# A change to a kernel

A Trainium2 kernel in raw Bass. Each change is traced through the code before it is run; then its result is given, and at the end why.

## The inputs

From the reference program:

~~~python
D_MODEL = 2048
BATCH = 1
SEQ = 256
DEPTH = 1
DEC_BATCH = 8
DEC_SEQ = 1
PAST_LEN = 2048
PAGE_SIZE = 128
A_GROUPS = 8
A_GROUP_DIM = D_MODEL // 16
A_WIDTH = A_GROUPS * A_GROUP_DIM
CHUNK = 128
B_HEADS = 8
B_HEAD_K = 128
B_HEAD_V = D_MODEL // 16
B_KW = B_HEADS * B_HEAD_K
B_VW = B_HEADS * B_HEAD_V
HGRN_CHUNK = 64
N_EXPERTS = 16
N_EXPERT_GROUPS = 4
EXPERTS_PER_GROUP = N_EXPERTS // N_EXPERT_GROUPS
TOP_K = 2
D_FF = D_MODEL // 2
ALPHA = (2.0 * DEPTH) ** 0.25
BETA = (8.0 * DEPTH) ** -0.25
LN_EPS = 1e-5
IN_COLS = 2 * A_WIDTH + 2 * B_KW + 2 * B_VW + 2 * D_MODEL
kernel_name = "hybrid_sgu_hgrn2_grouped_moe_deepnorm_step"
_drawn_inputs = setup_inputs
def setup_inputs(seed: int = 0) -> dict:
    key = jax.random.key(seed)
    ks = jax.random.split(key, 24)
    f32 = jnp.float32
    def nrm(k, shape, scale):
        return scale * jax.random.normal(k, shape, f32)
    return {
        "x_prompt": nrm(ks[0], (BATCH, SEQ, D_MODEL), 1.0),
        "x_sample": nrm(ks[1], (DEC_BATCH, DEC_SEQ, D_MODEL), 1.0),
        "state_hgrn": nrm(ks[2], (DEPTH, DEC_BATCH, B_HEADS, B_HEAD_K, B_HEAD_V), 0.5),
        "w_in": nrm(ks[3], (DEPTH, D_MODEL, IN_COLS), D_MODEL ** -0.5),
        "sgu_ln_g": 1.0 + nrm(ks[4], (DEPTH, A_WIDTH), 0.02),
        "sgu_ln_b": nrm(ks[5], (DEPTH, A_WIDTH), 0.02),
        "w_s": nrm(ks[6], (DEPTH, A_GROUPS, CHUNK, CHUNK), CHUNK ** -0.5),
        "b_s": 1.0 + nrm(ks[7], (DEPTH, A_GROUPS, CHUNK), 0.1),
        "lb_logits": nrm(ks[8], (DEPTH, B_KW), 0.5),
        "hgrn_norm_g": 1.0 + nrm(ks[9], (DEPTH, B_VW), 0.02),
        "w_out_a": nrm(ks[10], (DEPTH, A_WIDTH, D_MODEL), BETA * A_WIDTH ** -0.5),
        "w_out_b": nrm(ks[11], (DEPTH, B_VW, D_MODEL), BETA * B_VW ** -0.5),
        "w_o": nrm(ks[12], (DEPTH, D_MODEL, D_MODEL), BETA * D_MODEL ** -0.5),
        "ln1_g": 1.0 + nrm(ks[13], (DEPTH, D_MODEL), 0.02),
        "ln1_b": nrm(ks[14], (DEPTH, D_MODEL), 0.02),
        "router_w": nrm(ks[15], (D_MODEL, N_EXPERTS), D_MODEL ** -0.5),
        "router_b": nrm(ks[16], (N_EXPERTS,), 0.01),
        "w_gate": nrm(ks[17], (DEPTH, N_EXPERTS, D_MODEL, D_FF), D_MODEL ** -0.5),
        "w_up": nrm(ks[18], (DEPTH, N_EXPERTS, D_MODEL, D_FF), D_MODEL ** -0.5),
        "w_down": nrm(ks[19], (DEPTH, N_EXPERTS, D_FF, D_MODEL), BETA * D_FF ** -0.5),
        "ln2_g": 1.0 + nrm(ks[20], (DEPTH, D_MODEL), 0.02),
        "ln2_b": nrm(ks[21], (DEPTH, D_MODEL), 0.02),
    }
def setup_inputs(seed=0):
    import zlib
    import numpy as np
    out = dict(_drawn_inputs(seed))
    spreads = {}
    factors = {'sgu_ln_g': 22.142,
     'sgu_ln_b': 21.312,
     'hgrn_norm_g': 23.339,
     'ln2_g': 23.55,
     'ln2_b': 22.71,
     'router_b': 2.805,
     'b_s': 4.107}
    for name, (base, spread) in spreads.items():
        noise = np.random.default_rng([zlib.crc32(name.encode()), seed]).standard_normal(out[name].shape)
        drawn = base * np.exp(spread * noise) if base else spread * noise
        out[name] = __import__('jax').numpy.asarray(drawn.astype(out[name].dtype))
    for name, factor in factors.items():
        out[name] = (out[name] * factor).astype(out[name].dtype)
    return out
~~~

## The kernel

This version passes the check below. Parts that the changes do not touch are left out, as marked.

~~~python
from contextlib import ExitStack
import numpy as np
import concourse.bass as bass
from concourse import mybir
F32 = mybir.dt.float32
F32R = mybir.dt.float32r
I32 = mybir.dt.int32
ALU = mybir.AluOpType
ACT = mybir.ActivationFunctionType
AX = mybir.AxisListType
P = 128
D = 2048
NP_ = 256
NS = 8
T = NP_ + NS
KD = D // P
H = 8
W = H * P
FF = D // 2
E = 16
# ... lines 21 to 24 left out
NOVP = NOV // 2
NPAIR = E // 2
# ... lines 27 to 33 left out
N_IN = 80
# ... lines 35 to 38 left out
UNITS = 24
W_FREE = 8
LEVELS = 8
N_SC = 9
# ... lines 43 to 55 left out
def build(nc, x_t, w_in, ws_t, w00, b_s, lng, lnb, lbl, normg, state, woa, wob, wo, ln1g, ln1b, rw, rb,
          wg, wu, wd, ln2g, ln2b, y, st_p, st_s, v_s):
    with ExitStack() as ctx:
        def sem(name):
            return ctx.enter_context(nc.semaphore(name))
# ... lines 61 to 70 left out
        low, low_b = place("ring_low", [P, 4, SLOT])
        low_end, _ = place("low_end", [P, 2 * HT - SLOT])
        high, high_b = place("ring_high", [P, 4, SLOT])
        xt, xt_b = place("xt", [P, KD, T])
        reg_uv, uv_b = place("reg_uv", [P, 3 * HT])
        reg_pk, pk_b = place("reg_pk", [P, 2 * HT])
# ... lines 77 to 82 stand in the diff
        w_lo = parts("w_lo", [P, 4, QW], low_b)
        w_hi01 = parts("w_hi01", [P, 2, QW], low_b + 4 * 4 * QW)
        w_hi2 = parts("w_hi2", [P, QW], high_b + 4 * 13312)
        w_hi = [w_hi01[:, 0, :], w_hi01[:, 1, :], w_hi2[:, :]]
        w_early = [parts(f"w_early{a}", [P, QW], qg_b + 4 * a * HT) for a in range(2)]
        def hi_of(q):
# ... lines 89 to 146 left out
        ln2p = high[:, 0, :].rearrange("p (a c) -> p a c", c=D)
        ln2q = high[:, 1, 0:1024].rearrange("p (a c) -> p a c", c=512)
        acc = reg_qg[:, 0:2 * D].rearrange("p (a c) -> p a c", c=D)
        xtf = xt[:, :, :].rearrange("p k t -> p (k t)")
        hid = xtf[:, 0:512]
        hid_out = hid.rearrange("s (b w f) -> s b w f", b=2, w=2)
        def by_two(bank):
            return bank.rearrange("s (b f w) -> s b w f", b=2, w=2)
        hidt = xtf[:, 512:1024].rearrange("p (j f s) -> p j f s", j=4, f=2)
        ob = xtf[:, 1024:1024 + D]
        acc_s = xtf[:, 1024 + D:1536 + D]
        pick_t = xtf[:, 1536 + D:1536 + D + 2 * P + 32]
        ident, _ = place("ident", [P, P])
        ones, _ = place("ones", [P, P])
        before = reg_qg[:, 2 * D:2 * D + P]
# ... lines 162 to 164 left out
        def take(n):
            a = at[0]
            at[0] += n
            return small[:, a:a + n]
        eps = take(1)
        lbw = take(4 * H).rearrange("p (a h) -> p a h", h=H)
        omlb = take(H)
        ngain = take(H)
        w00b = take(H)
# ... lines 174 to 180 stand in the diff
        ecol = take(E)
        b64 = take(4)
        valid = take(3)
        fqk = take(3 * H * NS).rearrange("p (a h b) -> p a h b", a=3, b=NS)
        wt_at = fqk.rearrange("p a h b -> p (a h b)")[:, 0:3 * NITEM].rearrange("p (a i) -> p a i", i=NITEM)
        sel_at = take(3 * NITEM).rearrange("p (a i) -> p a i", i=NITEM)
        plan = take(1 + NOV).bitcast(I32)
# ... lines 188 to 209 left out
        more, number, which, wtmp = (rtake(4 * E).rearrange("p (e b) -> p e b", b=4) for _ in range(4))
# ... lines 211 to 223 left out
        psum = [ctx.enter_context(nc.psum_tensor(f"bank{b}", [P, 512], F32)) for b in range(8)]
        x_in = [sem(f"x_in{q}") for q in range(4)]; side_in = sem("side_in"); par_in = sem("par_in"); ws_ready = sem("ws_ready"); ln1_in = sem("ln1_in"); router_in = sem("router_in")
        landed = [sem(f"landed{s}") for s in range(8)]
        w_used = sem("w_used")
        first_in = [sem(f"first_in{c}") for c in range(4)]; first_hi = sem("first_hi"); first_lo = sem("first_lo")
        raw_in = [sem(f"raw_in{s}") for s in range(4)]; hi_ready = sem("hi_ready"); lo_ready = sem("lo_ready")
        xh_ready = sem("xh_ready"); xl_ready = sem("xl_ready"); yh_ready = sem("yh_ready"); yl_ready = sem("yl_ready")
        m_sum = sem("m_sum"); mh_ready = sem("mh_ready"); ml_ready = sem("ml_ready"); x_again_in = sem("x_again_in")
        consts = sem("consts"); warm = sem("warm"); pool_chain = sem("pool_chain")
        gemm = sem("gemm"); act_evac = sem("act_evac"); dve_evac = sem("dve_evac")
        lb_exp = sem("lb_exp"); lb_sub = sem("lb_sub")
        f_ready = sem("f_ready"); logf = sem("logf"); k_ready = sem("k_ready")
        i_tr = sem("i_tr"); i_ev = sem("i_ev"); v_tr = sem("v_tr"); v_ev = sem("v_ev")
        lvl_exp = sem("lvl_exp"); lvl_z = sem("lvl_z"); lvl_mm = sem("lvl_mm"); lvl_cp = sem("lvl_cp"); lvl_up = sem("lvl_up")
        kf_tr = sem("kf_tr"); kf_ev = sem("kf_ev"); st_mm = sem("st_mm"); st_ev = sem("st_ev")
        ks_tr = sem("ks_tr"); ks_ev = sem("ks_ev"); s0_in = [sem(f"s0_in{a}") for a in range(4)]
        s_vd = sem("s_vd"); s_mm = sem("s_mm"); s_new = sem("s_new"); s_o = sem("s_o"); s_out = [sem(f"s_out{a}") for a in range(4)]
        o_mm = sem("o_mm"); o_ev = sem("o_ev"); vs_tr = sem("vs_tr"); sgu_mm = sem("sgu_mm"); sgu_ev = sem("sgu_ev")
        v_ln = sem("v_ln"); v_ln_var = sem("v_ln_var"); v_std = sem("v_std")
        o_sq = sem("o_sq"); n_mm = sem("n_mm"); n_std = sem("n_std"); yb_ready = sem("yb_ready")
        upper_free = sem("upper_free"); outs = sem("outs"); vs_out = sem("vs_out")
        h_tr = sem("h_tr"); h_ev = sem("h_ev"); l_var = sem("l_var"); l_std = sem("l_std"); l_inv = sem("l_inv"); l_shift = sem("l_shift"); x1_ready = sem("x1_ready"); res_mm = sem("res_mm"); res_ev = sem("res_ev")
        rw_ready = sem("rw_ready"); sums_mm = sem("sums_mm"); sums_ready = sem("sums_ready"); raw_mm = sem("raw_mm"); raw_ev = sem("raw_ev"); lg_mm = sem("lg_mm"); r_max = sem("r_max"); r_exp = sem("r_exp")
        sel_ready = sem("sel_ready"); rank_mm = sem("rank_mm"); count_mm = sem("count_mm"); plan_ready = sem("plan_ready")
        picked = sem("picked"); g_mm = sem("g_mm"); g_ev = sem("g_ev")
# ... lines 249 to 255 stand in the diff
        LEVEL_AT = [I0 + 4, V0 + 1, V0 + 5, V0 + 10, V0 + 15, V0 + 18, V0 + 21, V0 + 24]
        KFIN_AT, STATE_AT = GA0 + 2, GA0 + 4
        SAMPLE_AT = STATE_AT + 1
        O_AT = SAMPLE_AT + H + 1
        SGU_AT = O_AT + 4
        NORM_AT = SGU_AT + 4
# ... lines 262 to 265 left out
        def _(sp):
            for c in range(4):
                col = TILE_COL[0] * P
                sp.dma_start(first_raw[:, 4 * c:4 * c + 4, :], w_in[4 * P * c:4 * P * (c + 1), col:col + FIRST * P].rearrange("(k p) n -> p k n", p=P)).then_inc(first_in[c], 16)
            for q in range(FIRST, QUANTA):
                if q >= FIRST + 2:
                    sp.wait_ge(gemm, max(FIRST, tiles_done(q - 4)))
                if q < N_IN:
                    col = TILE_COL[q] * P
                    src, kk = w_in[:, col:col + P], KD
                elif q < N_IN + Q_OUT:
                    j = (q - N_IN) // 2
                    src, kk = (woa, wob)[(q - N_IN) % 2][:, 2 * P * j:2 * P * (j + 1)], H
                else:
                    j = q - N_IN - Q_OUT
                    src, kk = wo[:, P * j:P * (j + 1)], KD
                sp.dma_start(raw_of(q).rearrange("p (k n) -> p k n", k=kk),
# ... lines 283 to 289 stand in the diff
                            m = 12 * a + 4 * part + q
# ... lines 291 to 300 stand in the diff
                with sp.Fori(0, pairs) as j:
                    e0 = sp.value_load(plan[0:1, bass.ds(j * 2 + 1, 1)], min_val=0, max_val=E - 1)
                    e1 = sp.value_load(plan[0:1, bass.ds(j * 2 + 2, 1)], min_val=0, max_val=E - 1)
                    expert_pair(j + NPAIR, (e0, e1))
            sp.wait_ge(w_used, pairs * UNITS + ((NPAIR - 1) * UNITS + W_FREE + 19))
            for a, par in enumerate((ln2g, ln2b)):
                sp.dma_start(ln2p[:, a, :], par.partition_broadcast(P)).then_inc(ln2_in, 16)
# ... lines 308 to 322 stand in the diff
            def link(ins):
                n[0] += 1
                ins.then_inc(pool_chain, 1)
                pool.wait_ge(pool_chain, n[0])
            with nc.allow_non_contiguous_dma("small parameters"):
                pool.dma_start(lbw[:, 0, :], lbl).then_inc(par_in, 16)
                pool.dma_start(ngain, normg).then_inc(par_in, 16)
                pool.dma_start(w00b, w00.partition_broadcast(P)).then_inc(par_in, 16)
            link(pool.memset(ident[:, :], 0.0))
            link(pool.affine_select(out=ident[:, :], in_=ident[:, :], compare_op=ALU.not_equal, fill=1.0, base=0,
                                    pattern=[[-1, P]], channel_multiplier=1))
            pool.memset(eps, EPS)
# ... lines 335 to 364 left out
            for h in range(H):
# ... lines 366 to 376 left out
                if h == 4:
                    pool.wait_ge(v_ln, 3)
                    pool.dma_start(v_s, vtm[0:NS, 2, :]).then_inc(vs_out, 16)
# ... lines 380 to 403 left out
            pool.nop().then_inc(quarter_ready, 1)
# ... lines 405 to 409 left out
        def _(pe):
# ... lines 411 to 586 left out
            for r in range(Q_OUT):
# ... lines 588 to 591 left out
                for f in range(2):
                    cols = slice(P * f, P * f + P)
# ... lines 594 to 613 left out
            for j in range(KD):
# ... lines 615 to 620 left out
                if j == 0:
                    pe.wait_ge(gemm, N_IN + N_OUT)
                    pe.sem_inc(w_used, 5)
# ... lines 624 to 661 left out
            def unit(i, m):
                pe.wait_ge(landed[slot_of(m)], i * 48 + 16 * (m // 8 + 1))
                return ring_slot(slot_of(m))
            def gate_or_up(i, a, part, q):
                wt = unit(i, 12 * a + 4 * part + q).rearrange("p (k n) -> p k n", k=4)
# ... lines 667 to 671 left out
                mm.then_inc(w_used, 1)
            def residual(c):
# ... lines 674 to 677 left out
                for a in range(2):
                    rows = slice(32 * a, 32 * a + KD)
                    for j in range(4):
                        row = 32 * a + 4 * c + j
# ... lines 682 to 696 left out
            def pick_transposed(i, first=False):
                pe.wait_ge(weighted, i + 1)
                if not first:
                    pe.wait_ge(sc_ev, i * N_SC)
                for tt in range(3):
                    m = P if tt < 2 else 32
                    mm = pe.transpose(psum[7][:, P * tt:P * tt + m], pick[0:m, tt, :, :].rearrange("p a s -> p (a s)"), ident[0:m, 0:m])
                mm.then_inc(pick_tr, 1)
            def down(i, a, gathered_next=True):
                pe.wait_ge(hid_ready, i * 2 + (a + 1))
                if a == 0 and not gathered_next:
                    pe.wait_ge(res_ev, 4)
                if a and gathered_next:
                    pe.wait_ge(g_ev, i * 4 + 10)
                for j in range(4):
                    mm = pe.transpose(psum[6][:, P * j:P * (j + 1)], hid[:, P * j:P * (j + 1)], ident[:, :])
                mm.then_inc(hid_tr, 1)
                pe.wait_ge(hid_ev, i * 2 + (a + 1))
                pe.wait_ge(ob_act, i * 2 + (a + 1))
                pe.wait_ge(ob_dve, i * 2 + (a + 1))
                for q in range(4):
                    wt = unit(i, 12 * a + 8 + q).rearrange("p (k n) -> p k n", k=2)
                    for kk in range(2):
                        k = 2 * q + kk
                        for nn in range(4):
# ... lines 722 to 727 stand in the diff
                pe.wait_ge(pick_ev, i + 1)
                for nn in range(4):
                    mm = pe.matmul(psum[6][32 * nn:32 * nn + 32, :], pick_t[:, 2 * P:2 * P + 32], ob[:, 512 * nn:512 * nn + 512], start=True, stop=True)
                mm.then_inc(sc_mm, 1)
                for b in range(1, N_SC):
                    tt, nn = divmod(b - 1, 4)
                    if b > 1:
                        pe.wait_ge(sc_ev, i * N_SC + (b - 1))
                    pe.matmul(psum[6 + b % 2][:, :], pick_t[:, P * tt:P * tt + P], ob[:, 512 * nn:512 * nn + 512], start=True, stop=True).then_inc(sc_mm, 1)
            def pair(i, first=False, last=False):
                expert(i, 0, not first, last)
# ... lines 739 to 748 stand in the diff
                pair(i)
            pair(NPAIR - 1, last=True)
            pe.wait_ge(plan_ready, 1)
            pairs = pe.value_load(plan[0:1, 0:1], min_val=0, max_val=NOVP)
            with pe.If(pairs > 0):
                gather(NPAIR)
                with pe.Fori(0, pairs) as j:
                    pair(j + NPAIR)
            pe.wait_ge(quarter_ready, 1)
            for n in range(2):
                pe.wait_ge(s_part, n + 1)
                pe.matmul(psum[n][:, 0:1], quarter, mv[:, 2, n:n + 1], start=True, stop=True).then_inc(s_avg, 1)
        @block.scalar
        def _(act):
# ... lines 763 to 768 left out
            def hi_part(q):
                if q < QUANTA:
# ... lines 771 to 774 left out
                    act.copy(hi_of(q), raw_of(q)).then_inc(hi_ready, 1)
            for c in range(4):
                act.dma_start(raw_x[:, 4 * c:4 * c + 4, :], x_t[4 * P * c:4 * P * (c + 1), :].rearrange("(k p) t -> p k t", p=P)).then_inc(x_in[c], 16)
            for c in range(4):
                act.wait_ge(x_in[c], 16)
                act.copy(x_hi[:, 4 * c:4 * c + 4, :], raw_x[:, 4 * c:4 * c + 4, :]).then_inc(xh_ready, 1)
                act.wait_ge(first_in[c], 16)
                for q in range(FIRST):
                    act.copy(chunk(hi_of(q), c), chunk_of(first_raw, q, c)).then_inc(first_hi, 1)
# ... lines 784 to 798 left out
            for n in range(N_IN):
                name, j = evac_of[n]
                act.wait_ge(gemm, n + 1)
                src = psum[n % 4][:, 0:T]
                if name == "f":
                    act.activation(pcum[:, j, :], src, ACT.Sigmoid)
                    act.activation(kf[:, j, :], src, ACT.Sigmoid, scale=-1.0).then_inc(act_evac, 1)
                else:
# ... lines 807 to 818 left out
                    act.activation(dest[name][:, j, :], src, func[name]).then_inc(act_evac, 1)
# ... lines 820 to 836 left out
                if n == LEVEL_AT[3] + 1:
                    for tt in range(3):
                        m = P if tt < 2 else NS
                        act.wait_ge(v_ln_var, tt + 1)
                        act.activation(mv[0:m, tt, 2:3], mv[0:m, tt, 1:2], ACT.Sqrt, bias=eps[0:m, :]).then_inc(v_std, 1)
# ... lines 842 to 844 left out
                if n == NORM_AT:
                    for h in range(H):
                        act.wait_ge(n_mm, h + 1)
                        act.activation(ostd[:, h, :], psum[4 + h % 4][:, 0:T], ACT.Sqrt, bias=eps, scale=1.0 / P).then_inc(n_std, 1)
                if n == Y_AT:
                    act.wait_ge(upper_free, 1)
                    for br, src in ((0, u), (1, qf)):
                        act.copy(y_parts[:, br, 0, :, :], src).then_inc(yh_ready, 1)
            for r in range(Q_OUT):
                if r + 3 < Q_OUT + 2:
                    hi_part(N_IN + r + 3)
                if r % 2 == 1:
                    act.wait_ge(m_sum, r // 2 + 1)
                    act.copy(m_hi[:, r - 1:r + 1, :], gb[:, r - 1:r + 1, :]).then_inc(mh_ready, 1)
            for j in range(KD):
                hi_part(N_IN + Q_OUT + j + 2)
            act.activation(spare[:, 0:1], eps, ACT.Sqrt)
            act.wait_ge(raw_mm, 1)
            act.copy(lg_fm, psum[7][0:E, 0:T]).then_inc(raw_ev, 1)
            act.wait_ge(l_var, 1)
            act.activation(mv[:, :, 2], mv[:, :, 1], ACT.Sqrt, bias=eps).then_inc(l_std, 1)
            act.activation(spare[:, 1:2], eps, ACT.Exp)
# ... lines 867 to 869 left out
            for r in range(4):
                for tt in range(3):
                    m = P if tt < 2 else NS
                    out = x1[0:m, tt, 512 * r:512 * r + 512]
                    bias, scale = nm[0:m, tt:tt + 1], mv[0:m, tt, 3:4]
                    if r < 3:
                        act.activation(out, out, ACT.Identity, bias=bias, scale=scale).then_inc(x1_ready, 1)
# ... lines 877 to 906 stand in the diff
            def link(ins):
                chain[0] += 1
                ins.then_inc(dve_chain, 1)
                dve.wait_ge(dve_chain, chain[0])
            def lo_to(q_end):
                while lo_next[0] <= min(q_end, QUANTA - 1):
                    q = lo_next[0]
                    dve.wait_ge(hi_ready, q + 1 - FIRST)
                    dve.tensor_tensor(lo_of(q), raw_of(q), hi_of(q).bitcast(F32), ALU.subtract).then_inc(lo_ready, 1)
# ... lines 916 to 919 left out
            for c in range(4):
                part = slice(4 * c, 4 * c + 4)
                dve.wait_ge(xh_ready, c + 1)
                dve.tensor_tensor(x_lo[:, part, :], raw_x[:, part, :], x_hi[:, part, :].bitcast(F32), ALU.subtract).then_inc(xl_ready, 1)
                for q in range(FIRST):
                    dve.wait_ge(first_hi, FIRST * c + q + 1)
                    dve.tensor_tensor(chunk_of(lo_first, q, c), chunk_of(first_raw, q, c), chunk(hi_of(q), c).bitcast(F32), ALU.subtract).then_inc(first_lo, 1)
# ... lines 927 to 929 left out
            dve.tensor_tensor(lbw[:, 1, :], lbw[:, 0, :], lbw[:, 0, :], ALU.subtract).then_inc(lb_sub, 1)
# ... lines 931 to 935 left out
            for h in range(H):
# ... lines 937 to 939 left out
                ins = dve.tensor_scalar(kf[:, h, :], kf[:, h, :], omlb[:, h:h + 1], None, ALU.mult)
# ... lines 941 to 963 left out
            def decay(lv, n):
# ... lines 965 to 970 left out
                dve.tensor_tensor(halves(pcum, h, 1), halves(pcum, h, 1), total(pcum, h, 0), ALU.add).then_inc(lvl_up, 1)
# ... lines 972 to 991 left out
            for tt in range(3):
                m = P if tt < 2 else NS
                row = vtm[0:m, tt, :]
                for j in range(2):
                    ins = dve.bn_stats(stat[0:m, tt, j, :], row[:, 512 * j:512 * j + 512])
                link(ins)
                dve.bn_aggr(mv[0:m, tt, 0:2], stat[0:m, tt, 0:2, :].rearrange("p n s -> p (n s)")).then_inc(v_ln_var, 1)
                dve.wait_ge(v_ln_var, tt + 1)
            level_done(3, LEVEL_AT[3])
            for tt in range(3):
                lo_to(U0 - 2 + tt)
                m = P if tt < 2 else NS
                row = vtm[0:m, tt, :]
# ... lines 1005 to 1022 left out
            for r in range(2):
                ins = dve.tensor_copy(scum[:, 4 * r:4 * r + 4, 0:P], psum[4 + r][:, :].rearrange("p (h v) -> p h v", v=P))
            ins.then_inc(st_ev, 1)
            dve.wait_ge(ks_tr, 1)
            for r in range(2):
                ins = dve.tensor_copy(ks_rows[0:NS, 512 * r:512 * r + 512], psum[6 + r][0:NS, :])
            ins.then_inc(ks_ev, 1)
            for h in range(H):
# ... lines 1031 to 1039 left out
                for r in range(2):
                    ins = dve.tensor_tensor(s0b[a][:, 4 * r:4 * r + 4, :], s0b[a][:, 4 * r:4 * r + 4, :],
# ... lines 1042 to 1064 left out
            for h in range(H):
                ins = dve.scalar_tensor_tensor(out=qf[:, h, :], in0=qf[:, h, :], scalar=ngain[:, h:h + 1], in1=gf[:, h, :],
                                               op0=ALU.mult, op1=ALU.mult)
            for r in range(4):
# ... lines 1069 to 1071 left out
                ins = dve.reciprocal(ostd[:, two, :], ostd[:, two, :])
# ... lines 1073 to 1092 left out
            for r in range(Q_OUT):
                if r == SUMS_AT:
                    dve.wait_ge(router_in, 16 * 4)
                    for a, out in enumerate((rwg, rwb)):
                        ins = dve.tensor_tensor(out, rw_fm, ln1_fm[:, a, :].unsqueeze(2).broadcast_to([P, KD, E]), ALU.mult)
                    ins.then_inc(rw_ready, 1)
                if r == SUMS_AT + 2:
                    dve.wait_ge(sums_mm, 1)
                    for a, out in enumerate((wsum, bsum)):
                        ins = dve.tensor_reduce(out.unsqueeze(2), psum[7][:, KD * E * a:KD * E * (a + 1)].rearrange("p (k e) -> p e k", e=E), AX.X, ALU.add)
                    link(ins)
                    dve.tensor_tensor(bsum, bsum, rbw, ALU.add).then_inc(sums_ready, 1)
                for f in range(2):
# ... lines 1106 to 1108 left out
                    if r % 2 == 0:
                        ins = dve.tensor_tensor(ga[:, j, :], ga[:, j, :], psum[n % 4][:, 0:T], ALU.mult)
# ... lines 1111 to 1126 left out
            def last_stats(half):
                for tt in range(3):
                    m = P if tt < 2 else NS
                    dve.wait_ge(h_tr, 9 + 3 * half + tt + 1)
                    ins = dve.bn_stats(stat[0:m, tt, 3 + half, :], psum[4 + tt][0:m, 256 * half:256 * half + 256])
                return ins
            for j in range(KD):
# ... lines 1134 to 1141 left out
                dve.scalar_tensor_tensor(out=xt[:, j, :], in0=xt[:, j, :], scalar=ALPHA, in1=psum[n % 4][:, 0:T],
                                         op0=ALU.mult, op1=ALU.add).then_inc(dve_evac, 1)
# ... lines 1144 to 1150 left out
            for tt in range(3):
                m = P if tt < 2 else NS
                ins = dve.bn_aggr(mv[0:m, tt, 0:2], stat[0:m, tt, :, :].rearrange("p n s -> p (n s)"))
            ins.then_inc(l_var, 1)
            dve.wait_ge(l_std, 1)
            dve.reciprocal(mv[:, :, 3], mv[:, :, 2]).then_inc(l_inv, 1)
# ... lines 1157 to 1160 left out
            for tt in range(3):
                ins = dve.scalar_tensor_tensor(out=logit[:, tt, :], in0=wsum, scalar=nm[:, tt:tt + 1], in1=bsum, op0=ALU.mult, op1=ALU.add)
            link(ins)
            dve.wait_ge(lg_mm, 1)
            for tt in range(3):
                m = P if tt < 2 else NS
                ins = dve.scalar_tensor_tensor(out=logit[0:m, tt, :], in0=psum[0][0:m, E * tt:E * (tt + 1)], scalar=mv[0:m, tt, 3:4],
# ... lines 1168 to 1170 left out
            dve.tensor_tensor(logit, logit, r1[:, :, 0:1].broadcast_to([P, 3, E]), ALU.subtract).then_inc(r_max, 1)
# ... lines 1172 to 1199 left out
            def take_gathered(p):
                for r in range(4):
                    dve.wait_ge(g_mm, p * 4 + (r + 1))
                    for k in range(4 * r, 4 * r + 4):
                        ins = dve.tensor_scalar(xg[:, k, :], psum[7 - r % 2][:, P * (k % 4):P * (k % 4) + P], gain_fm[:, 0, k:k + 1], gain_fm[:, 1, k:k + 1],
                                                ALU.mult, ALU.add)
                    ins.then_inc(g_ev, 1)
            dve.sem_inc(ob_dve, 1)
# ... lines 1208 to 1222 left out
            def further_block(j):
                link(dve.tensor_scalar(which, number, float(j), None, ALU.is_equal))
                link(dve.tensor_tensor(which, which, more, ALU.mult))
                link(dve.tensor_reduce(of_block, which, AX.X, ALU.add))
                for tt in range(3):
                    link(dve.tensor_tensor(wtmp, sel_at[:, tt, 0:E].unsqueeze(2).broadcast_to([P, E, 4]), b64.unsqueeze(1).broadcast_to([P, E, 4]), ALU.subtract))
                    link(dve.tensor_tensor(wtmp, wtmp, which, ALU.mult))
                    link(dve.tensor_reduce(r1[:, tt, 0:1], wtmp, AX.XY, ALU.add))
                dve.tensor_copy(sel_at[:, :, E + j:E + j + 1], r1[:, :, 0:1])
                link(dve.tensor_tensor(comb, wt_at[:, :, 0:E], of_block.unsqueeze(1).broadcast_to([P, 3, E]), ALU.mult))
                dve.tensor_reduce(wt_at[:, :, E + j:E + j + 1], comb, AX.X, ALU.add)
                link(dve.tensor_tensor(of_block, of_block, ecol, ALU.mult))
                link(dve.tensor_reduce(planf[:, 1 + j:2 + j], of_block, AX.X, ALU.add))
            def plan_end():
                link(dve.tensor_reduce(planf[:, 0:1], nmore, AX.X, ALU.add))
                link(dve.tensor_scalar(evens, ecol[:, 0:NOVP], 2.0, None, ALU.mult))
                link(dve.tensor_tensor(evens, planf[:, 0:1].broadcast_to([P, NOVP]), evens, ALU.is_gt))
                link(dve.tensor_reduce(planf[:, 0:1], evens, AX.X, ALU.add))
                dve.tensor_copy(plan, planf).then_inc(plan_ready, 1)
# ... lines 1242 to 1249 stand in the diff
                dve.tensor_copy(ob[64 * a:64 * a + 64, 1024:1536], psum[5][0:64, :])
                dve.tensor_copy(ob[64 * a:64 * a + 64, 1536:2048], psum[5][64:128, :]).then_inc(ob_dve, 1)
            def add_scattered(i):
                dve.wait_ge(sc_mm, i * N_SC + 1)
                dve.tensor_tensor(acc_s, acc_s, psum[6][:, :], ALU.add).then_inc(sc_ev, 1)
                for b in range(1, N_SC):
                    tt, nn = divmod(b - 1, 4)
                    part = acc[:, tt, 512 * nn:512 * nn + 512]
                    dve.wait_ge(sc_mm, i * N_SC + (b + 1))
                    dve.tensor_tensor(part, part, psum[6 + b % 2][:, :], ALU.add).then_inc(sc_ev, 1)
# ... lines 1260 to 1262 left out
            def residual(c):
                gain, bias = psum[2 + 2 * (c % 2)], psum[3 + 2 * (c % 2)]
                quad = slice(32 * c, 32 * c + 32)
                first = slice(0, 32)
                dve.wait_ge(res_mm, c + 1)
                for tt in range(2):
                    part = acc[:, tt, 512 * c:512 * c + 512]
                    dve.scalar_tensor_tensor(out=part1[:, tt, :], in0=natural(tt, slice(0, P), c), scalar=ALPHA, in1=gain[:, :], op0=ALU.mult, op1=ALU.mult)
                    dve.scalar_tensor_tensor(out=part, in0=bias[:, :], scalar=ALPHA, in1=part, op0=ALU.mult, op1=ALU.add)
                dve.scalar_tensor_tensor(out=part1[quad, 2, :], in0=natural(2, first, c), scalar=ALPHA, in1=gain[first, :], op0=ALU.mult, op1=ALU.mult)
                dve.scalar_tensor_tensor(out=acc_s[quad, :], in0=bias[quad, :], scalar=ALPHA, in1=acc_s[quad, :], op0=ALU.mult, op1=ALU.add).then_inc(res_ev, 1)
                dve.wait_ge(res_ev, c + 1)
                for tt in range(2):
                    part = acc[:, tt, 512 * c:512 * c + 512]
                    dve.tensor_tensor(part, part, part1[:, tt, :], ALU.add)
                link(dve.tensor_tensor(acc_s[quad, :], acc_s[quad, :], part1[quad, 2, :], ALU.add))
            def pair(i, last=False):
                weigh(i)
                if last:
                    for c in range(4):
                        residual(c)
                hidden(i, 0)
# ... lines 1285 to 1295 stand in the diff
            choose_next(0)
            for j in range(1, 5):
                further_block(j)
            result(0, 0)
            for j in range(5, NOV):
                further_block(j)
            plan_end()
            hidden(0, 1)
            take_gathered(1)
            result(0, 1)
            add_scattered(0)
            with dve.Fori(1, NPAIR - 1) as i:
                pair(i)
            pair(NPAIR - 1, last=True)
            dve.wait_ge(plan_ready, 1)
            pairs = dve.value_load(plan[0:1, 0:1], min_val=0, max_val=NOVP)
            with dve.If(pairs > 0):
                choose(NPAIR)
# ... lines 1314 to 1358 stand in the diff
    from concourse.bass_utils import run_bass_kernel_spmd as run
    a = {k: np.asarray(v) for k, v in inputs.items()}
    f32 = {
        "x_t": np.concatenate([a["x_prompt"][0], a["x_sample"][:, 0]]).T,
        "w_in": a["w_in"][0],
# ... lines 1364 to 1387 left out
~~~

## The check

Each version is built for the chip and then run in the instruction-level simulator with its race detector on. The run must end, and the outputs must be finite and agree with the reference within bounds. A version can fail by a data race, a semaphore race, a deadlock, NaN or inf, wrong values, a read of memory that it has not written, or a refusal by the build. The simulator fills memory that was never written with NaN and refuses most reads of bytes that still belong to an earlier tile.

## Change 1, to the kernel above

~~~diff
--- before.py
+++ after.py
@@ -77,6 +77,8 @@
         reg_qg, qg_b = place("reg_qg", [P, 2 * HT])
         def ring_slot(s):
             return low[:, s, :] if s < 4 else high[:, s - 4, :]
+        def by_block(slot):
+            return slot.rearrange("p (k n) -> p k n", k=8)
         def slot_of(m):
             return (m + 3) % 8
         raw_w = low[:, 0:2, :].rearrange("p s (h w) -> p (s h) w", w=QW)
@@ -174,7 +176,7 @@
         stat = take(90).rearrange("p (a n s) -> p a n s", a=3, s=6)
         mv = take(3 * 4).rearrange("p (a s) -> p a s", s=4)
         nm = take(3)
-        spare = take(2)
+        spare = take(3)
         iota_far = take(CAP)
         iota_i = take(CAP).bitcast(I32)
         order = take(EG * EG).rearrange("p (e f) -> p e f", f=EG)
@@ -249,7 +251,7 @@
         silu = sem("silu"); hid_ready = sem("hid_ready"); hid_tr = sem("hid_tr"); hid_ev = sem("hid_ev")
         ob_act = sem("ob_act"); ob_dve = sem("ob_dve"); weighted = sem("weighted"); pick_tr = sem("pick_tr"); pick_ev = sem("pick_ev")
         sc_mm = sem("sc_mm"); sc_ev = sem("sc_ev")
-        ln2_in = sem("ln2_in"); ln2q_in = sem("ln2q_in"); quarter_ready = sem("quarter_ready"); s_part = sem("s_part"); s_avg = sem("s_avg"); y_shift = sem("y_shift"); y_norm = sem("y_norm"); y_ready = sem("y_ready"); ys_ready = sem("ys_ready"); y_out = sem("y_out")
+        ln2_in = sem("ln2_in"); ln2q_in = sem("ln2q_in"); quarter_ready = sem("quarter_ready"); s_part = sem("s_part"); s_avg = sem("s_avg"); y_shift = sem("y_shift"); lob_act = sem("lob_act"); lob_dve = sem("lob_dve"); acc_new = sem("acc_new"); y_mul = sem("y_mul"); y_ready = sem("y_ready"); ys_ready = sem("ys_ready"); y_out = sem("y_out")
         zeroed = sem("zeroed"); dve_chain = sem("dve_chain")
         I0, V0, U0, GA0, GB0 = (start_of(s) for s in ("i", "v", "u", "ga", "gb"))
         DIAG_AT, I_TR_AT, V_TR_AT = I0 + 1, (I0 + 5, V0), (V0 + 4, V0 + 8)
@@ -283,7 +285,7 @@
                              src.rearrange("(k p) n -> p k n", p=P)).then_inc(raw_in[q % 4], 16)
                 if q == N_IN + 8:
                     sp.dma_start(xt[:, :, :], x_t.rearrange("(k p) t -> p k t", p=P)).then_inc(x_again_in, 16)
-            def expert_pair(i, experts):
+            def expert_pair(i, experts, last=False):
                 for a in range(2):
                     for part, wt in enumerate((wg, wu, wd)):
                         for q in range(4):
@@ -291,10 +293,15 @@
                             s = slot_of(m)
                             sp.wait_ge(w_used, i * UNITS + (W_FREE + m - 7))
                             rows = (FF if part == 2 else D) // 4
-                            src = wt[experts[a], q * rows:(q + 1) * rows, :].rearrange("(p k) n -> p (k n)", p=P)
-                            sp.dma_start(ring_slot(s), src).then_inc(landed[s], 16)
-            with sp.Fori(0, NPAIR) as i:
+                            if last and m >= UNITS - 4:
+                                src = wt[experts[a], :, 512 * q:512 * q + 512].rearrange("(k p) n -> p k n", p=P)
+                                sp.dma_start(by_block(ring_slot(s)), src).then_inc(landed[s], 16)
+                            else:
+                                src = wt[experts[a], q * rows:(q + 1) * rows, :].rearrange("(p k) n -> p (k n)", p=P)
+                                sp.dma_start(ring_slot(s), src).then_inc(landed[s], 16)
+            with sp.Fori(0, NPAIR - 1) as i:
                 expert_pair(i, (i * 2, i * 2 + 1))
+            expert_pair(NPAIR - 1, (E - 2, E - 1), last=True)
             sp.wait_ge(plan_ready, 1)
             pairs = sp.value_load(plan[0:1, 0:1], min_val=0, max_val=NOVP)
             with sp.If(pairs > 0):
@@ -308,15 +315,15 @@
             for a, par in enumerate((ln2g, ln2b)):
                 for nn in range(4):
                     sp.dma_start(ln2q[32 * nn:32 * nn + 32, a, :], par[512 * nn:512 * nn + 512].partition_broadcast(32)).then_inc(ln2q_in, 16)
-            sp.wait_ge(y_ready, 1)
-            sp.dma_start(y[0:P, :], acc[:, 0, :]).then_inc(y_out, 16)
-            sp.wait_ge(ys_ready, 1)
-            for nn in range(4):
-                sp.dma_start(y[2 * P:2 * P + NS, 512 * nn:512 * nn + 512], acc_s[32 * nn:32 * nn + NS, :]).then_inc(y_out, 16)
-            for n, cols in ((2, slice(0, D // 2)), (3, slice(D // 2, D))):
-                sp.wait_ge(y_ready, n)
-                sp.dma_start(y[P:2 * P, cols], acc[:, 1, cols]).then_inc(y_out, 16)
-            sp.wait_ge(y_out, 16 * 7)
+            for tt in range(2):
+                for c in range(4):
+                    sp.wait_ge(y_ready, 4 * tt + c + 1)
+                    sp.dma_start(y[P * tt:P * tt + P, 512 * c:512 * c + 512], acc[:, tt, 512 * c:512 * c + 512]).then_inc(y_out, 16)
+                if tt == 0:
+                    sp.wait_ge(ys_ready, 1)
+                    for nn in range(4):
+                        sp.dma_start(y[2 * P:2 * P + NS, 512 * nn:512 * nn + 512], acc_s[32 * nn:32 * nn + NS, :]).then_inc(y_out, 16)
+            sp.wait_ge(y_out, 16 * 12)
         @block.gpsimd
         def _(pool):
             n = [0]
@@ -722,6 +729,42 @@
                             mm = pe.matmul(psum[4 + nn // 2][64 * (nn % 2):64 * (nn % 2) + 64, :], hidt[:, k % 4, k // 4, :],
                                            wt[:, kk, 512 * nn:512 * nn + 512], start=(k == 0), stop=(k == 7))
                     mm.then_inc(w_used, 1)
+            def down_last(i):
+                pe.wait_ge(hid_ready, i * 2 + 2)
+                for j in range(4):
+                    mm = pe.transpose(psum[6][:, P * j:P * (j + 1)], hid[:, P * j:P * (j + 1)], ident[:, :])
+                mm.then_inc(hid_tr, 1)
+                pe.wait_ge(hid_ev, i * 2 + 2)
+                pe.wait_ge(ob_act, i * 2 + 2)
+                pe.wait_ge(ob_dve, i * 2 + 2)
+                pe.wait_ge(pick_ev, i + 1)
+                for c in range(4):
+                    if c >= 2:
+                        pe.wait_ge(lob_act, c - 1)
+                        pe.wait_ge(lob_dve, c - 1)
+                    wt = by_block(unit(i, 20 + c))
+                    for k in range(8):
+                        for half in range(2):
+                            mm = pe.matmul(psum[4 + c % 2][64 * half:64 * half + 64, 0:256], hidt[:, k % 4, k // 4, :],
+                                           wt[:, k, 256 * half:256 * half + 256], start=(k == 0), stop=(k == 7))
+                    mm.then_inc(w_used, 1)
+                    if c:
+                        scatter_last(i, c - 1)
+                scatter_last(i, 3)
+                for nn in range(4):
+                    mm = pe.matmul(psum[4][32 * nn:32 * nn + 32, :], pick_t[:, 2 * P:2 * P + 32], ob[:, 512 * nn:512 * nn + 512], start=True, stop=True)
+                mm.then_inc(sc_mm, 1)
+            def scatter_last(i, c):
+                if c < 3:
+                    pe.wait_ge(lob_act, c + 1)
+                    pe.wait_ge(lob_dve, c + 1)
+                else:
+                    pe.wait_ge(ob_act, i * 2 + 3)
+                    pe.wait_ge(ob_dve, i * 2 + 3)
+                for tt in range(2):
+                    if c:
+                        pe.wait_ge(sc_ev, i * N_SC + 2 * (c - 1) + tt + 1)
+                    pe.matmul(psum[6 + tt][:, :], pick_t[:, P * tt:P * tt + P], ob[:, 512 * c:512 * c + 512], start=True, stop=True).then_inc(sc_mm, 1)
             def scatter(i):
                 pe.wait_ge(ob_act, i * 2 + 3)
                 pe.wait_ge(ob_dve, i * 2 + 3)
@@ -739,10 +782,12 @@
                 pick_transposed(i, first)
                 down(i, 0, not last)
                 expert(i, 1)
-                if not last:
+                if last:
+                    down_last(i)
+                else:
                     gather(i + 1)
-                down(i, 1, not last)
-                scatter(i)
+                    down(i, 1)
+                    scatter(i)
             pe.wait_ge(picked, 1)
             pair(0, first=True)
             with pe.Fori(1, NPAIR - 1) as i:
@@ -877,30 +922,39 @@
                     else:
                         act.activation(in_four(out), by_four(psum[4 + tt][0:m, :]), ACT.Identity, bias=bias, scale=scale).then_inc(x1_ready, 1)
             act.sem_inc(ob_act, 1)
-            def pair(i):
+            def pair(i, last=False):
                 for a in range(2):
                     act.wait_ge(w_used, i * UNITS + (W_FREE + 12 * a + 8))
-                    act.activation(hid_out, by_two(psum[2 * a][:, :]), ACT.Silu).then_inc(silu, 1)
+                    if last and a:
+                        act.activation(hid, psum[2][:, :], ACT.Silu).then_inc(silu, 1)
+                    else:
+                        act.activation(hid_out, by_two(psum[2 * a][:, :]), ACT.Silu).then_inc(silu, 1)
                     if a == 0:
                         act.wait_ge(pick_tr, i + 1)
                         act.copy(pick_t, psum[7][:, 0:2 * P + 32]).then_inc(pick_ev, 1)
                     act.wait_ge(hid_tr, i * 2 + (a + 1))
                     act.copy(hidt.rearrange("p j f s -> p (j f s)"), psum[6][:, :]).then_inc(hid_ev, 1)
-                    act.wait_ge(w_used, i * UNITS + (W_FREE + 12 * a + 12))
-                    act.copy(ob[64 * a:64 * a + 64, 0:512], psum[4][0:64, :])
-                    act.copy(ob[64 * a:64 * a + 64, 512:1024], psum[4][64:128, :]).then_inc(ob_act, 1)
-            with act.Fori(0, NPAIR) as i:
+                    if last and a:
+                        act.activation(spare[:, 2:3], eps, ACT.Sqrt)
+                        for c in range(4):
+                            act.wait_ge(w_used, i * UNITS + (W_FREE + 20 + c + 1))
+                            act.copy(ob[64:128, 512 * c:512 * c + 256], psum[4 + c % 2][0:64, 0:256]).then_inc(lob_act if c < 3 else ob_act, 1)
+                    else:
+                        act.wait_ge(w_used, i * UNITS + (W_FREE + 12 * a + 12))
+                        act.copy(ob[64 * a:64 * a + 64, 0:512], psum[4][0:64, :])
+                        act.copy(ob[64 * a:64 * a + 64, 512:1024], psum[4][64:128, :]).then_inc(ob_act, 1)
+            with act.Fori(0, NPAIR - 1) as i:
                 pair(i)
+            pair(NPAIR - 1, last=True)
             act.wait_ge(plan_ready, 1)
             pairs = act.value_load(plan[0:1, 0:1], min_val=0, max_val=NOVP)
             with act.If(pairs > 0):
                 with act.Fori(0, pairs) as j:
                     pair(j + NPAIR)
-            for n, (m, row) in enumerate(((mv[:, 0, :], acc[:, 0, :]), (mv[:, 2, :], acc_s), (mv[:, 1, :], acc[:, 1, :]))):
-                act.wait_ge(l_var, n + 2)
-                act.activation(m[:, 2:3], m[:, 1:2], ACT.Sqrt, bias=eps).then_inc(l_std, 1)
-                act.wait_ge(y_shift, n + 1)
-                act.activation(row, row, ACT.Identity, bias=m[:, 0:1], scale=m[:, 3:4]).then_inc(y_norm, 1)
+            act.wait_ge(l_var, 2)
+            act.activation(mv[:, 0:2, 2], mv[:, 0:2, 1], ACT.Sqrt, bias=eps).then_inc(l_std, 1)
+            act.wait_ge(l_var, 3)
+            act.activation(mv[:, 2, 2:3], mv[:, 2, 1:2], ACT.Sqrt, bias=eps).then_inc(l_std, 1)
         @block.vector
         def _(dve):
             chain = [0]
@@ -1242,8 +1296,23 @@
             def weigh(p):
                 dve.tensor_tensor(pick[:, :, :, :], pick[:, :, :, :], wt_at[:, :, bass.ds(p * 2, 2)].unsqueeze(3).broadcast_to([P, 3, 2, CAP]),
                                   ALU.mult).then_inc(weighted, 1)
-            def hidden(i, a):
+            def out_part(i, c):
+                dve.wait_ge(w_used, i * UNITS + (W_FREE + 20 + c + 1))
+                dve.tensor_copy(ob[64:128, 512 * c + 256:512 * c + 512], psum[4 + c % 2][64:128, 0:256]).then_inc(lob_dve if c < 3 else ob_dve, 1)
+            def add_part(i, c):
+                for tt in range(2):
+                    part = acc[:, tt, 512 * c:512 * c + 512]
+                    dve.wait_ge(sc_mm, i * N_SC + (2 * c + tt + 1))
+                    dve.tensor_tensor(part, part, psum[6 + tt][:, :], ALU.add).then_inc(sc_ev, 1)
+                for tt in range(2):
+                    dve.wait_ge(sc_ev, i * N_SC + (2 * c + tt + 1))
+                    ins = dve.bn_stats(stat[:, tt, c, :], acc[:, tt, 512 * c:512 * c + 512])
+                return ins
+            def hidden(i, a, last=False):
                 dve.wait_ge(silu, i * 2 + (a + 1))
+                if last:
+                    dve.tensor_tensor(hid, hid, psum[3][:, :], ALU.mult).then_inc(hid_ready, 1)
+                    return
                 dve.tensor_tensor(hid_out, hid_out, by_two(psum[2 * a + 1][:, :]), ALU.mult).then_inc(hid_ready, 1)
             def result(i, a):
                 dve.wait_ge(w_used, i * UNITS + (W_FREE + 12 * a + 12))
@@ -1285,11 +1354,19 @@
                 if not last:
                     choose_next(i)
                 result(i, 0)
-                hidden(i, 1)
-                if not last:
+                hidden(i, 1, last)
+                if last:
+                    out_part(i, 0)
+                    for c in range(3):
+                        out_part(i, c + 1)
+                        add_part(i, c)
+                    link(add_part(i, 3))
+                    dve.wait_ge(sc_mm, i * N_SC + N_SC)
+                    dve.tensor_tensor(acc_s, acc_s, psum[4][:, :], ALU.add).then_inc(sc_ev, 1)
+                else:
                     take_gathered(i + 1)
-                result(i, 1)
-                add_scattered(i)
+                    result(i, 1)
+                    add_scattered(i)
             weigh(0)
             further_block(0)
             hidden(0, 0)
@@ -1314,45 +1391,57 @@
                 take_gathered(NPAIR)
                 with dve.Fori(0, pairs) as j:
                     pair(j + NPAIR)
-            def tile_stats(tt):
-                for j in range(4):
-                    ins = dve.bn_stats(stat[:, tt, j, :], acc[:, tt, 512 * j:512 * j + 512])
+                for tt in range(2):
+                    for c in range(4):
+                        dve.wait_ge(sc_ev, pairs * N_SC + NPAIR * N_SC)
+                        ins = dve.bn_stats(stat[:, tt, c, :], acc[:, tt, 512 * c:512 * c + 512])
                 link(ins)
+            ms = mv[:, 2, :]
+            for tt in range(2):
                 dve.bn_aggr(mv[:, tt, 0:2], stat[:, tt, 0:4, :].rearrange("p n s -> p (n s)")).then_inc(l_var, 1)
-            def scale_and_shift(n, m):
-                dve.wait_ge(l_std, n + 2)
-                link(dve.reciprocal(m[:, 3:4], m[:, 2:3]))
-                dve.scalar_tensor_tensor(out=m[:, 0:1], in0=m[:, 0:1], scalar=-1.0, in1=m[:, 3:4],
-                                         op0=ALU.mult, op1=ALU.mult).then_inc(y_shift, 1)
-            ms = mv[:, 2, :]
             dve.wait_ge(sc_ev, pairs * N_SC + NPAIR * N_SC)
             link(dve.bn_stats(stat[:, 2, 0, :], acc_s))
             dve.bn_aggr(ms[:, 0:2], stat[:, 2, 0, :]).then_inc(s_part, 1)
-            tile_stats(0)
+            dve.wait_ge(l_std, 2)
+            link(dve.reciprocal(mv[:, 0:2, 3], mv[:, 0:2, 2]))
+            dve.wait_ge(ln2_in, 32)
+            def centred(n):
+                tt, c = divmod(n, 4)
+                cols = slice(512 * c, 512 * c + 512)
+                dve.scalar_tensor_tensor(out=acc[:, tt, cols], in0=acc[:, tt, cols], scalar=mv[:, tt, 0:1], in1=ln2p[:, 0, cols],
+                                         op0=ALU.subtract, op1=ALU.mult).then_inc(y_mul, 1)
+            def scaled(n):
+                tt, c = divmod(n, 4)
+                cols = slice(512 * c, 512 * c + 512)
+                dve.wait_ge(y_mul, n + 1)
+                dve.scalar_tensor_tensor(out=acc[:, tt, cols], in0=acc[:, tt, cols], scalar=mv[:, tt, 3:4], in1=ln2p[:, 1, cols],
+                                         op0=ALU.mult, op1=ALU.add).then_inc(y_ready, 1)
+            centred(0)
             dve.wait_ge(s_part, 1)
             dve.wait_ge(s_avg, 1)
+            centred(1)
             link(dve.tensor_tensor(ms[:, 2:3], ms[:, 0:1], psum[0][:, 0:1], ALU.subtract))
+            scaled(0)
             link(dve.tensor_tensor(ms[:, 2:3], ms[:, 2:3], ms[:, 2:3], ALU.mult))
+            centred(2)
             dve.tensor_tensor(ms[:, 1:2], ms[:, 1:2], ms[:, 2:3], ALU.add).then_inc(s_part, 1)
-            scale_and_shift(0, mv[:, 0, :])
+            scaled(1)
+            centred(3)
+            scaled(2)
             dve.wait_ge(s_avg, 2)
             dve.tensor_copy(ms[:, 0:1], psum[0][:, 0:1])
             dve.tensor_copy(ms[:, 1:2], psum[1][:, 0:1]).then_inc(l_var, 1)
-            tile_stats(1)
-            scale_and_shift(1, ms)
-            dve.wait_ge(ln2_in, 32)
-            dve.wait_ge(y_norm, 1)
-            link(dve.tensor_tensor(acc[:, 0, :], acc[:, 0, :], ln2p[:, 0, :], ALU.mult))
-            scale_and_shift(2, mv[:, 1, :])
-            dve.tensor_tensor(acc[:, 0, :], acc[:, 0, :], ln2p[:, 1, :], ALU.add).then_inc(y_ready, 1)
+            scaled(3)
+            centred(4)
+            dve.wait_ge(l_std, 3)
+            link(dve.reciprocal(ms[:, 3:4], ms[:, 2:3]))
             dve.wait_ge(ln2q_in, 16 * 8)
-            dve.wait_ge(y_norm, 2)
-            link(dve.tensor_tensor(acc_s, acc_s, ln2q[:, 0, :], ALU.mult))
-            dve.tensor_tensor(acc_s, acc_s, ln2q[:, 1, :], ALU.add).then_inc(ys_ready, 1)
-            dve.wait_ge(y_norm, 3)
-            for cols in (slice(0, D // 2), slice(D // 2, D)):
-                link(dve.tensor_tensor(acc[:, 1, cols], acc[:, 1, cols], ln2p[:, 0, cols], ALU.mult))
-                dve.tensor_tensor(acc[:, 1, cols], acc[:, 1, cols], ln2p[:, 1, cols], ALU.add).then_inc(y_ready, 1)
+            link(dve.scalar_tensor_tensor(out=acc_s, in0=acc_s, scalar=ms[:, 0:1], in1=ln2q[:, 0, :], op0=ALU.subtract, op1=ALU.mult))
+            dve.scalar_tensor_tensor(out=acc_s, in0=acc_s, scalar=ms[:, 3:4], in1=ln2q[:, 1, :], op0=ALU.mult, op1=ALU.add).then_inc(ys_ready, 1)
+            for n in range(5, 8):
+                centred(n)
+                scaled(n - 1)
+            scaled(7)
 def kernel(**inputs):
     import numpy as np
     import concourse.bacc as bacc
~~~

### Trace

1. Hunks in order.
 - `by_block` is a view of a ring slot as 8 blocks of 512.
 - `spare` grows from 2 to 3 columns.
 - Semaphores: `y_norm` goes; `lob_act`, `lob_dve`, `acc_new`, `y_mul` arrive.
 - SP: the last static expert pair is peeled, and its units 20..23 load column blocks of `wd`.
 - SP: the `y` stores become 8 blocks plus 4 sample stores, total 12.
 - PE: `down_last` and `scatter_last` on banks 4, 5, 6, 7.
 - ACT: `pair(last=True)`, and the final normalisation becomes two Sqrts.
 - DVE: `out_part`, `add_part`, `hidden(last)`, statistics inside `dve.If(pairs > 0)`, and a new tail of `centred` and `scaled`.

2. Does the new weight layout agree with the hidden layout? Peeled unit q holds rows `(k p)`, columns 512q..512q+511, so block k row p is FF row 128k+p. The size is 8*512 = 4096 per partition, equal to the old 2*2048. With the last `hid` stored unpermuted, transposed block j has column 128j+p of each 512 half, and `hidt[:, k % 4, k // 4, :]` is FF 512*(k//4)+128*(k%4)+p = 128k+p. The layouts agree. `silu` writes `hid` from bank 2, and `hidden` multiplies by bank 3, which are banks 2a and 2a+1 for a=1.

3. Ring counts. `unit(i, 20 + c)` waits 48i+16*(20//8+1) = 48i+48, the third load of that slot. `down_last` increments `w_used` once per c, four in all, like the old units 20..23. ACT and DVE wait for `W_FREE + 20 + c + 1`: c=0 gives 21 units used and c=3 gives 24. The counts close.

4. Banks 4 and 5. c=0 writes bank 4, c=1 bank 5, and c=2 bank 4 after `lob_act` >= 1 and `lob_dve` >= 1; c=3 waits for 2. ACT reads partitions 0:64 while DVE reads 64:128 of the same bank. Is that a collision? The Trainium skill's PSUM page says different quadrants of one bank may be accessed together, and these are quadrants 0-1 against 2-3. Each half's `start=True` clears only its own quadrants. The final sample matmuls overwrite bank 4 after `scatter_last(i, 2)` has waited for `lob_act` and `lob_dve` >= 3, covering c=2's evacuation. This closes.

5. Scatter counts for i=7. `scatter_last` gives two increments of `sc_mm` per c, 8 in all, and the sample matmul gives the ninth; N_SC is 9. At c=1, tt=0 PE waits `sc_ev` >= 64, which is `add_part` c=0, tt=0. At c=3, tt=1 it waits 69, which is c=2, tt=1. Bank 6 was drained under `hid_ev`, bank 7 under `pick_ev`. DVE adds eight times and then adds bank 4 into `acc_s`, reaching 72. `ob_act` is 1+14+1+1 = 17 at the end, and `scatter_last(i, 3)` waits 7*2+3 = 17. `ob_dve` matches.

6. Statistics of the last pair. The bn_stats in `add_part` waits for its own `sc_ev`, so `acc` has landed. All four residual calls precede `hidden(i, 0)`, so the residual is in the sum. `stat[:, tt, 0..3, :]` is complete after `link(add_part(i, 3))`. For `pairs > 0` the statistics are redone inside the If.

7. Is `link(ins)` inside `dve.If(pairs > 0)` sound? `link` raises the build-time `chain[0]` whether or not the branch is taken at run time. With `pairs == 0`, the increment is skipped but the next `link(dve.bn_stats(stat[:, 2, 0, :], acc_s))` waits for a count one too high. Call the value before the If K: the semaphore reaches K+1, the wait asks for K+2. That hangs. With `pairs > 0` it does not. The inputs decide the branch: 264 tokens with top 2 give 33 per expert on average against a block of 64, so zero is likely but not provable here. Whether `choose` links too is in left-out lines. The finding is conditional.

8. `l_var` before and after. The router stage increments it once: 1. In the new tail, the loop
 `for tt in range(2): dve.bn_aggr(mv[:, tt, 0:2], ...).then_inc(l_var, 1)`
 gives 2 for tt=0 and 3 for tt=1. The sample copy `dve.tensor_copy(ms[:, 1:2], psum[1][:, 0:1]).then_inc(l_var, 1)` gives 4.

9. ACT's waits against these. `act.wait_ge(l_var, 2)` precedes `act.activation(mv[:, 0:2, 2], mv[:, 0:2, 1], ACT.Sqrt, ...)`. That input is column 1 of both tiles: `mv[:, 0, 1]` and `mv[:, 1, 1]`. Value 2 says only that tt=0's bn_aggr has completed. Could another wait on ACT cover tt=1? The preceding printed waits are `w_used` in the last pair and `plan_ready`, both met by work before the aggregates. Nothing orders DVE's write of `mv[:, 1, 0:2]` with ACT's read of `mv[:, 1, 1]`. This is a read and write of the same bytes on two engines.

10. The second wait is short too. `act.wait_ge(l_var, 3)` is met by tt=1's aggregate, while its Sqrt reads `mv[:, 2, 1:2]`. DVE still has to write that variance three times: the bn_aggr into `ms[:, 0:2]`, the add of the squared difference, and the copy from bank 1 which raises `l_var` to 4. ACT therefore reads and overwrites (`ms[:, 2:3]` is also DVE's scratch) with no order. `l_std` reaches 3 early, so DVE's reciprocal may use a wrong deviation.

11. Which fault is met first? The aggregates and ACT's first Sqrt stand before the `link` of step 7: both bn_aggr are issued with no wait between, and ACT is released by the first. The unordered pair thus exists with the If taken or skipped, before the hang.

12. Remaining tail. `scaled(n)` waits `y_mul` >= n+1 after `centred(n)`, and the order of calls keeps n ascending on both. `y_ready` reaches 8, with SP waiting 4tt+c+1, and stores 8+4 = 12 of 16. The formula (x-mean)*gain*rstd+bias is right. `spare[:, 2:3]` is written by a dummy Sqrt only and fits the wider take.

13. Forecast. The down projection, ring and scatter hold. The `l_var` thresholds are one short for both Sqrts on every schedule: the first races with tile 1's bn_aggr. The possible hang of step 7 lies behind it. A data race on `mv` is the expected first report.

Verdict before the run: it fails with a data race (chance of passing: 3 in 100).

### Result

The version failed with a data race.

~~~text
RaceCondition: Single-core race (core 0)
READ(small_69) without proper synchronization with prior op WRITE(small_69) which is DVE instruction #921, but this READ is only synchronized with DVE instructions through #920.
Prior Instruction I-11093 : DVE BNStatsAggregate out=[dt.float32@small_69_set+151:[[616, 128], [1, 2]]] in=[dt.float32@small_69_set+87:[[616, 128], [1, 24]]]  update:S[l_var]++1
Current Instruction I-9450 : ACT Activation wait:S[l_var]>=2 out=[dt.float32@small_69_set+149:[[616, 128], [4, 2]]] in=[dt.float32@small_69_set+148:[[616, 128], [4, 2]], dt.float32@small_69_set:[[616, 128], [1, 1]], 1, 0] func=ActivationFunctionType.Sqrt  update:S[l_std]++1
~~~

## Trying a fix

Step 9 found it: ACT's `l_var>=2` reaches only DVE #920, tile 0's aggregate; #921 writes +151 and +152, and ACT reads +148 and +152. Waits of 3 and 4 mend steps 9 and 10. Step 7's `link` must leave the If; `acc_s`'s unconditional one can cover it.

~~~diff
--- before.py
+++ after.py
@@ -952,7 +952,7 @@
                 with act.Fori(0, pairs) as j:
                     pair(j + NPAIR)
-            act.wait_ge(l_var, 2)
+            act.wait_ge(l_var, 3)
             act.activation(mv[:, 0:2, 2], mv[:, 0:2, 1], ACT.Sqrt, bias=eps).then_inc(l_std, 1)
-            act.wait_ge(l_var, 3)
+            act.wait_ge(l_var, 4)
             act.activation(mv[:, 2, 2:3], mv[:, 2, 1:2], ACT.Sqrt, bias=eps).then_inc(l_std, 1)
         @block.vector
@@ -1395,11 +1395,10 @@
                     for c in range(4):
                         dve.wait_ge(sc_ev, pairs * N_SC + NPAIR * N_SC)
-                        ins = dve.bn_stats(stat[:, tt, c, :], acc[:, tt, 512 * c:512 * c + 512])
-                link(ins)
+                        dve.bn_stats(stat[:, tt, c, :], acc[:, tt, 512 * c:512 * c + 512])
             ms = mv[:, 2, :]
+            dve.wait_ge(sc_ev, pairs * N_SC + NPAIR * N_SC)
+            link(dve.bn_stats(stat[:, 2, 0, :], acc_s))
             for tt in range(2):
                 dve.bn_aggr(mv[:, tt, 0:2], stat[:, tt, 0:4, :].rearrange("p n s -> p (n s)")).then_inc(l_var, 1)
-            dve.wait_ge(sc_ev, pairs * N_SC + NPAIR * N_SC)
-            link(dve.bn_stats(stat[:, 2, 0, :], acc_s))
             dve.bn_aggr(ms[:, 0:2], stat[:, 2, 0, :]).then_inc(s_part, 1)
             dve.wait_ge(l_std, 2)
~~~

ACT's first Sqrt now follows both aggregates, and its second follows the copy that raises `l_var` to 4. DVE reaches that copy without needing the second Sqrt, so no cycle arises. The linked `bn_stats` of `acc_s` stands after the If and before every aggregate, so it covers the recomputed statistics, and the chain count is the same on both branches. The risk left is a second fault hidden in the new tail or in left-out lines; a pass is likely. Chance of passing: 85 in 100.

The patched version passed the check.

The run confirms that the patched version passes on the branch these inputs take; the output does not say which, no run tested the hunks one by one, and it was not run on a chip. The patch cures the race and, by the code, the hang of step 7. The prompt aggregates now follow the statistics of `acc_s`, which gives up their earlier place. That the chain count agrees on both branches is likely, as `choose` is left out.

## Why change 1 failed

A wait for at least a count covers only the increments that it counts and what is ordered before them. Where nothing else orders a write before its reader, the threshold must reach that write's increment. Here nothing else on ACT covered tile 1's aggregate, and the message names that write.

The original kernel waited `n + 2` and took one row of `mv` per Sqrt, in the order in which DVE raised `l_var`. Its `tile_stats`, with their `link`, stood outside the If.

A chip would be exposed too, since the Trainium skill says engines are independent and unsynchronised access to one memory is a real hazard. ACT could take a stale variance, above all in the second Sqrt, whose final value depends on a later exchange with PE.

The trace in hindsight. Steps 8 and 9 decided it. Step 10's second short wait is real by the code and is mended by the 4, though no run reported it. Step 7's hang, for `pairs` equal to 0, also follows from the code: the build-time count rises while the increment is skipped. The patched version has no `link` among the recomputed statistics, and the one on `acc_s` runs on both branches. Whether these inputs skip that branch is left open here.

To carry over. When one instruction replaces several and reads what separate increments announced, recount the semaphore and wait for the last of those writes, unless another order already covers it. A build-time chained wait placed inside a runtime branch also needs checking with the branch skipped.
